# A change to a kernel

A Trainium2 kernel in raw Bass. Each change is traced through the code before it is run; then its result is given, and at the end why.

## The inputs

From the reference program:

~~~python
D_MODEL = 1024
BATCH = 1
SEQ = 512
DEPTH = 2
CHUNK = 64
Q_BLOCK = 128
N_MIXERS = 2
DIFF_HEADS = 8
DIFF_HEAD_DIM = D_MODEL // (2 * DIFF_HEADS)
SB_HEADS = 16
SB_HEAD_DIM = D_MODEL // SB_HEADS
N_GROUPS = 4
EXPERTS_PER_GROUP = 8
N_EXPERTS = N_GROUPS * EXPERTS_PER_GROUP
TOP_K = 2
EXPERT_HIDDEN = D_MODEL // 2
MOE_BLOCK = 128
RMS_EPS = 1e-6
SUBLN_EPS = 1e-5
MEM_LEN = 256
EPS = 1e-6
GLA_HEADS = 4
GLA_DV = 96
GLA_DK = 48
GLA_QK = GLA_HEADS * GLA_DK
GLA_WIDTH = GLA_HEADS * GLA_DV
GLA_GATE_RANK = 16
GLA_TAU = 16.0
GLA_CHUNK = 64
CONV_WIDTH = 256
CONV_K = 3
MLA_HEADS = 6
MLA_NOPE = 64
MLA_ROPE = 32
MLA_V = 64
MLA_Q_RANK = 256
MLA_KV_RANK = 256
MLA_WIDTH = MLA_HEADS * MLA_V
ROPE_BASE = 10000.0
D_MIX = GLA_WIDTH + CONV_WIDTH + MLA_WIDTH
MEM_HEADS = 4
MEM_HEAD_DIM = 128
MEM_INNER = MEM_HEADS * MEM_HEAD_DIM
IN_WIDTH = sum(IN_SPLITS)
_drawn_inputs = setup_inputs
def setup_inputs(seed=0):
    out = dict(first_inputs(seed))
    for name, value in second_inputs(seed + 1).items():
        if name != "x":
            out[name + "_2"] = value
    return out
def setup_inputs(seed=0):
    import zlib
    import numpy as np
    out = dict(_drawn_inputs(seed))
    spreads = {}
    factors = {'norm1_g': 3.373,
     'diff_lambda_k1': 8.0,
     'diff_lambda_q2': 8.0,
     'diff_subln_g': 3.934,
     'router_group_b': 5.185,
     'router_expert_b': 3.932,
     'gla_b_gate_2': 8.0,
     'gla_norm_2': 5.772,
     'mla_q_norm_2': 8.0,
     'mla_kv_norm_2': 8.0,
     'norm_xattn_2': 8.0,
     'norm_mem_2': 8.0,
     'norm_final_2': 2.826}
    for name, (base, spread) in spreads.items():
        noise = np.random.default_rng([zlib.crc32(name.encode()), seed]).standard_normal(out[name].shape)
        drawn = base * np.exp(spread * noise) if base else spread * noise
        out[name] = __import__('jax').numpy.asarray(drawn.astype(out[name].dtype))
    for name, factor in factors.items():
        out[name] = (out[name] * factor).astype(out[name].dtype)
    return out
~~~

## The kernel

This version passes the check below. Parts that the changes do not touch are left out, as marked.

~~~python
import math
from contextlib import ExitStack
import numpy as np
import concourse.bass as bass
from concourse import mybir
F32 = mybir.dt.float32
F32R = mybir.dt.float32r
I32 = mybir.dt.int32
ALU = mybir.AluOpType
ACT = mybir.ActivationFunctionType
AX = mybir.AxisListType.X
P = 128
D = 1024
S = 512
T = S // P
KD = D // P
DEPTH = 2
BANK = 512
BANKS = 8
SLOTS = 4
SLOT = 4096
# ... lines 22 to 24 left out
DIFF_LAMBDA_INIT = 0.8 - 0.6 * math.exp(0.0)
SB_HEADS = 16
HD = 64
# ... lines 28 to 38 left out
MEM = 256
MT = MEM // P
GH, GDK, GDV, CHUNK = 4, 48, 96, 64
GQK, GV = GH * GDK, GH * GDV
CW = 256
MH, NOPE, ROPE, MV = 6, 64, 32, 64
MQ = NOPE + ROPE
RANK = 256
XH, XD = 4, 128
# ... lines 48 to 91 left out
        self.kind, self.arg, self.fill, self.load, self.turn, self.residual = kind, arg, fill, load, turn, residual
        self.scaled, self.grouped, self.tiles_before = scaled, grouped, tiles_before
        self.updates = updates
def attention_steps(heads, ahead, per_head):
    steps = heads * T
    order = [(what, 0) for what in per_head]
    for s in range(steps + ahead + 1):
# ... lines 99 to 104 left out
        if s > ahead:
            order.append(("values", s - ahead - 1))
    return order
# ... lines 108 to 115 stand in the diff
    numbered = [what_s for what_s in diff_order() if what_s[0] != "mod_rest"]
    return {what_s: n for n, what_s in enumerate(numbered)}
def gla_fill(stage, what, h, part=0):
    first = stage.fill + 16
# ... lines 120 to 125 left out
_T0 = 6.28125
_T1 = float(np.float32(np.floor((2 * math.pi - _T0) * 2 ** 20) / 2 ** 20))
# ... lines 128 to 136 stand in the diff
        kinds += [("mod", layer), ("norm", ("first1", layer)), ("qkv", layer),
                  ("diff" if layer == 0 else "stick", layer)]
# ... lines 139 to 143 left out
    for layer in range(DEPTH):
        kinds += [("norm", ("mix", layer)), ("project", layer), ("latent_up", layer), ("latent", layer),
                  ("gla", layer), ("conv", layer), ("mtrans", layer), ("mix_out", layer),
                  ("norm", ("xattn", layer)), ("xq", layer), ("norm", ("mem", layer)), ("xkv", layer),
# ... lines 148 to 161 stand in the diff
    }
    plan, last_reader, fill, seen, residual, updates, scaled, grouped, tiles = [], [], 0, {}, None, 0, 0, 0, 0
    for kind, arg in kinds:
# ... lines 165 to 178 left out
        if kind in ("attn_out", "mix_out", "x_out"):
            residual = ("fills", fill)
        if kind in ("combine", "final"):
# ... lines 182 to 185 left out
def build_program(nc, x, c, norm1_g, norm2_g, ada_w, ada_b, diff_w_in, diff_w_out,
# ... lines 187 to 192 left out
    _, table_at = shape_constants()
    TABLE_WIDTH = tables.shape[1]
    plan, last_reader = plan_stages()
    ctx = ExitStack()
    with ctx:
        def sbuf(name, shape, dtype=F32):
            return ctx.enter_context(nc.sbuf_tensor(name, shape, dtype))
        def semaphore(name):
            return ctx.enter_context(nc.semaphore(name))
# ... lines 202 to 206 left out
        HT, HT_R = twofold("normed_by_feature", [P, KD, S])
        BIGA, BIGA_R = twofold("projections", [P, T * 3136])
        RING, RING_R = twofold("weight_ring", [P, SLOTS, SLOT])
        X = sbuf("residual", [P, T, D])
        GB = sbuf("gates", [P, 2, D])
        SCR, SCR_R = twofold("scratch", [P, 6144])
        CON = sbuf("constants", [P, TABLE_WIDTH])
        COLS = sbuf("columns", [P, 4, KD])
        GCOL = sbuf("gain_columns", [P, 10, KD])
        PS = ctx.enter_context(nc.psum_tensor("banks", [P, BANKS, BANK], F32))
# ... lines 217 to 224 left out
        ones = const("ones")
# ... lines 226 to 230 left out
        LAMV = sbuf("lambda_vectors", [P, 4, HD])
        LAM = sbuf("lambda", [P, 8])
        SUBG = sbuf("subln_gain", [P, 2])
        MODC = sbuf("modulation_columns", [P, 4, KD])
        CCOL = sbuf("condition", [P, 4, KD])
        RW = sbuf("router_weights", [P, KD, GROUPS + EXPERTS])
        RB = sbuf("router_bias", [P, GROUPS + EXPERTS])
        WTS = sbuf("expert_weights", [P, 2, T])
        TABI = sbuf("slot_table", [P, 2, TABLE], I32)
        CTRL = sbuf("block_experts", [1, MAX_BLOCKS + 8], I32)
# ... lines 241 to 251 stand in the diff
        at = table_at["alibi"][0]
# ... lines 253 to 259 stand in the diff
        slot_loaded = [semaphore(f"slot_loaded{n}") for n in range(SLOTS)]
        inputs_in = semaphore("inputs_in")
# ... lines 262 to 264 left out
        def full_wait(eng, n):
            eng.wait_ge(bank_full[n % BANKS], n // BANKS + 1)
        def drained_wait(eng, n):
            eng.wait_ge(bank_drained[n % BANKS], n // BANKS + 1)
        def free_wait(eng, n):
            if n >= BANKS:
                eng.wait_ge(bank_drained[n % BANKS], n // BANKS)
        def loaded_wait(eng, u):
            eng.wait_ge(slot_loaded[u % SLOTS], 16 * (u // SLOTS + 1))
        def bank(n):
            return PS[:, n % BANKS, :]
        def slot(u, width, k=KD):
            return RING[:, u % SLOTS, 0:k * width].rearrange("p (k n) -> p k n", k=k)
        def residual_wait(eng, stage, t=None):
# ... lines 279 to 282 left out
            if how == "updates":
                eng.wait_ge(residual_written, n - T + 1 + tiles[-1])
            else:
                for tile in tiles:
                    drained_wait(eng, n + 2 * tile)
                    drained_wait(eng, n + 2 * tile + 1)
        residual_written = semaphore("residual_written")
        act_prepared = semaphore("act_prepared")
        dve_prepared = semaphore("dve_prepared")
        sumsq_ready = semaphore("sumsq_ready")
        rstd_ready = semaphore("rstd_ready")
        xn_ready = semaphore("xn_ready")
        chunk_high = semaphore("chunk_high")
        chunk_low = semaphore("chunk_low")
        unit_low = semaphore("unit_low")
# ... lines 298 to 304 stand in the diff
        group_normed = semaphore("group_normed")
        negmax_ready = semaphore("negmax_ready")
# ... lines 307 to 346 left out
        late_inputs_in = semaphore("late_inputs_in")
# ... lines 348 to 378 left out
        Y2 = BIGA[:, 0:8192].rearrange("p (j t n) -> p j t n", j=2, t=T)
        PART = SLOT // 2
        PART_AT = [RING[:, n // 2, PART * (n % 2):PART * (n % 2 + 1)] for n in range(2 * SLOTS)]
# ... lines 382 to 392 stand in the diff
        VM = SCR[:, 4608:6144].rearrange("p (t h n) -> p t h n", t=T, h=MH)
        XQT = BIGA[:, 0:2048].rearrange("p (h s) -> p h s", h=XH)
        XKT = BIGA[:, 2048:3072].rearrange("p (h s) -> p h s", h=XH)
# ... lines 396 to 426 left out
        def gate_piece(n):
# ... lines 428 to 430 left out
            first = (GV if j == 1 else 0) + half * width
# ... lines 432 to 462 left out
        def gains(stage):
            which, layer = stage.arg
# ... lines 465 to 470 left out
            return X, T, GCOL[:, {"mix": 4, "xattn": 6}[which] + layer, :], None
        def lane_columns(stage, k):
            if stage.arg[0] == "first2":
# ... lines 474 to 479 stand in the diff
        STICK_AT = [0, 512, 1024, 896]
        STICK_N = [S - P * kt for kt in range(T)]
# ... lines 482 to 484 left out
        def soft_plan(stage):
            if stage.kind == "latent":
                order = attention_steps(MH, AHEAD, ("turn_q", "turn_k"))
                return order, MH, float(MQ) ** -0.5, lambda i: P * (i + 1), MV, GV + CW
            order = attention_steps(XH, AHEAD, ())
            return order, XH, float(XD) ** -0.5, lambda i: MEM, XD, 0
        def by_row(w, n0, n1):
            return w[:, n0:n1].rearrange("(p k) n -> p k n", p=P)
        def by_chunk(w, n0, n1):
            return w[:, n0:n1].rearrange("(k p) n -> p k n", p=P)
        def weight_loads(stage):
            loads = whole_loads(stage)
# ... lines 497 to 505 stand in the diff
            if stage.kind == "attn_out":
                w = diff_w_out[0] if layer == 0 else sb_w_out[0]
                return [(BANK, KD, by_chunk(w, n * BANK, (n + 1) * BANK)) for n in range(2)]
# ... lines 509 to 528 left out
        def product_after(stage, steps=1):
            after = plan[plan.index(stage) + steps]
            return after if after.units else None
# ... lines 532 to 540 stand in the diff
            for n, v in enumerate((diff_lambda_q1, diff_lambda_k1, diff_lambda_q2, diff_lambda_k2)):
                late.append((LAMV[:, n, :], v[0].partition_broadcast(P)))
            for n, g in enumerate((norm1_g, norm2_g, norm_mix_2, norm_xattn_2, norm_mem_2)):
                for layer in range(DEPTH):
                    if n == 1:
                        late.append((GCOL[:, 2 * n + layer, :].rearrange("p (h k) -> p h k", h=2), g[layer].rearrange("(h p k) -> p h k", h=2, p=P)))
                    else:
                        late.append((GCOL[:, 2 * n + layer, :], g[layer].rearrange("(p k) -> p k", p=P)))
            assert (len(first), len(late)) == (N_FIRST, N_LATE)
            for dst, src in first:
# ... lines 551 to 568 stand in the diff
                    by_lane = RW.rearrange("p (h k) n -> p h k n", h=2)
# ... lines 570 to 574 left out
                    sp.dma_start(RB[:, 0:GROUPS], router_group_b[layer].partition_broadcast(P)).then_inc(router_in, 16)
                    sp.dma_start(RB[:, GROUPS:], router_expert_b[layer].rearrange("g e -> (g e)").partition_broadcast(P)).then_inc(router_in, 16)
                if stage.kind == "final":
                    residual_wait(sp, stage)
                    g = final_norm_g if stage.arg == 0 else norm_final_2
                    sp.dma_start(GB[:, 0, :], g.partition_broadcast(P)).then_inc(gain_in, 16)
# ... lines 581 to 585 left out
                if stage.kind == "project":
# ... lines 587 to 590 left out
                    sp.dma_start(GN[:, :], gla_norm_2[layer].partition_broadcast(P)).then_inc(mixer_in, 16)
                    sp.dma_start(CWT[:, :, :], conv_w_2[layer].partition_broadcast(P)).then_inc(mixer_in, 16)
                    sp.dma_start(RG[:, 0, :], mla_q_norm_2[layer].rearrange("(p k) -> p k", p=P)).then_inc(mixer_in, 16)
                    sp.dma_start(RG[:, 1, :], mla_kv_norm_2[layer].rearrange("(p k) -> p k", p=P)).then_inc(mixer_in, 16)
                for n, load in enumerate(weight_loads(stage)):
# ... lines 596 to 599 left out
                    if u == SLOTS:
# ... lines 601 to 613 stand in the diff
                if stage.kind == "experts":
# ... lines 615 to 644 left out
        def _(pe):
            def fill_done(last, n):
                last.then_inc(bank_full[n % BANKS], 1)
            pe.wait_ge(inputs_in, 16 * N_FIRST)
            for stage in plan:
# ... lines 650 to 670 stand in the diff
                        n = f0 + k
                        free_wait(pe, n)
# ... lines 673 to 677 left out
                def unit_ready(i):
                    loaded_wait(pe, u0 + 2 * i + 1)
# ... lines 680 to 694 left out
                if stage.kind == "qkv":
                    for j in range(24):
                        if j % 4 == 0:
                            w_high, w_low = unit_ready(j // 4)
                        cols = slice((j % 4) * P, (j % 4 + 1) * P)
# ... lines 700 to 705 left out
                if stage.kind in ("xq", "xkv"):
                    norm_fill = f0 - KD
                    if stage.kind == "xq":
                        cols, v_tiles = S, 0
                    else:
                        cols, v_tiles = MEM, MT
# ... lines 712 to 721 left out
                    for t in range(v_tiles):
                        n = f0 + XH + t
                        if t == 0:
                            loaded_wait(pe, u0 + 1)
                            w = slot(u0 + 1, BANK)
                        free_wait(pe, n)
# ... lines 728 to 730 left out
                if stage.kind == "diff":
                    for n in range(f0 - BANKS, f0):
                        drained_wait(pe, n)
# ... lines 734 to 745 stand in the diff
                        n = made[what, s]
                        h, i = divmod(s, T)
                        rows = slice(i * P, (i + 1) * P)
                        free_wait(pe, n)
# ... lines 750 to 756 left out
                        if what == "values":
                            drained_wait(pe, made["turned", s])
# ... lines 759 to 814 left out
                if stage.kind in ("attn_out", "mix_out") and stage.units:
                    units = [unit_ready(0)]
                    for t in range(T):
                        cols = slice(t * P, (t + 1) * P)
# ... lines 819 to 935 left out
                if stage.kind in ("latent", "xattn"):
# ... lines 937 to 942 left out
                    made = {what_s: n for n, what_s in enumerate(order, f0)}
# ... lines 944 to 970 left out
                if stage.kind == "gla":
# ... lines 972 to 1004 left out
                    def outputs(h, n):
# ... lines 1006 to 1008 left out
                        for t in range(T):
                            cols = slice(t * GDV, (t + 1) * GDV)
# ... lines 1011 to 1017 left out
                    for h in range(GH):
# ... lines 1019 to 1030 left out
                        for t in range(T):
                            cols = slice(t * P, (t + 1) * P)
# ... lines 1033 to 1051 left out
        def _(act):
            own = [0]
            def settle(instruction):
                own[0] += 1
                instruction.then_inc(act_done, 1)
                act.wait_ge(act_done, own[0])
            def drained(instruction, n):
                instruction.then_inc(bank_drained[n % BANKS], 1)
            def unit_high(stage, i):
                if i == stage.units:
# ... lines 1062 to 1080 stand in the diff
                    src, tiles = (X, T) if stage.kind == "final" else gains(stage)[0:2]
                    if src is not X:
                        act.wait_ge(late_inputs_in, 16 * (N_LATE + stage.arg[1] + 1))
# ... lines 1084 to 1089 left out
                if stage.kind == "norm":
                    _, tiles, gain, shift = gains(stage)
                    if stage.arg[0] == "first2":
                        for t in range(T):
                            act.wait_ge(xn_ready, stage.tiles_before + t + 1)
# ... lines 1095 to 1100 stand in the diff
                            full_wait(act, n)
                            bias = 0.0 if shift is None else shift[:, k:k + 1]
                            drained(act.activation(HT[:, k, 0:tiles * P], bank(n)[:, 0:tiles * P], ACT.Identity, bias=bias, scale=gain[:, k:k + 1]), n)
                        if product_after(stage):
                            drained_wait(act, n)
                            act.copy(HT_HIGH[:, k, :], HT[:, k, :]).then_inc(chunk_high, 1)
# ... lines 1107 to 1120 left out
                if stage.kind == "diff":
                    made = {what_s: f0 + n for what_s, n in diff_fills().items()}
# ... lines 1123 to 1227 left out
                if stage.kind in ("latent", "xattn"):
                    order, heads, scale, span, dv, _ = soft_plan(stage)
                    made = {what_s: n for n, what_s in enumerate(order, f0)}
# ... lines 1231 to 1296 left out
        def _(pool):
            own = [0]
            def settle(instruction):
                own[0] += 1
                instruction.then_inc(pool_done, 1)
                pool.wait_ge(pool_done, own[0])
# ... lines 1303 to 1305 left out
            def silu_piece(stage, n):
                j, t, cols, gate, room = gate_piece(n)
# ... lines 1308 to 1314 left out
            def past_only(buf, done):
                for at in STICK_AT:
# ... lines 1317 to 1332 stand in the diff
                if stage.kind == "latent_up":
                    pool.wait_ge(squares_ready, squares_before(stage) + 1)
# ... lines 1335 to 1399 left out
        def _(dve):
            own = [0]
            def settle(instruction):
                own[0] += 1
                instruction.then_inc(dve_done, 1)
                dve.wait_ge(dve_done, own[0])
            def drained(instruction, n):
                instruction.then_inc(bank_drained[n % BANKS], 1)
            def unit_low_half(stage, i):
# ... lines 1409 to 1411 left out
                loaded_wait(dve, u + 1)
                dve.tensor_tensor(rounded_slot(u, width), slot(u, width), rounded_slot(u + 1, width).bitcast(F32), ALU.subtract).then_inc(unit_low, 1)
            def chunk_low_half(product, k):
                dve.wait_ge(chunk_high, product.splits_before + k + 1)
                dve.tensor_tensor(HT_LOW[:, k, :], HT[:, k, :], HT_HIGH[:, k, :].bitcast(F32), ALU.subtract).then_inc(chunk_low, 1)
            dve.wait_ge(inputs_in, 16 * N_FIRST)
            dve.wait_ge(act_prepared, 1)
# ... lines 1419 to 1465 stand in the diff
                        src_ap, dst = bank(n)[:, 0:tiles * P], HT[:, k, 0:tiles * P]
                        if shift is None:
                            drained(dve.tensor_scalar(dst, src_ap, gain[:, k:k + 1], None, ALU.mult), n)
                        else:
                            drained(dve.tensor_scalar(dst, src_ap, gain[:, k:k + 1], shift[:, k:k + 1], ALU.mult, ALU.add), n)
# ... lines 1471 to 1478 left out
                if stage.kind == "qkv":
# ... lines 1480 to 1487 left out
                    for j in range(1, 8, 2):
                        n = f0 + 16 + j
                        full_wait(dve, n)
                        drained(dve.tensor_copy(V[:, j % T, (j // T) * BANK:(j // T + 1) * BANK], bank(n)), n)
# ... lines 1492 to 1506 stand in the diff
                            if r >= 3:
                                full_wait(dve, made["turned", r - 3])
                            for m in range(2):
                                n = made[f"map{m}", r]
                                full_wait(dve, n)
                                drained(dve.scalar_tensor_tensor(SA(r)[:, m, 0:L], const("alibi")[:, S - L:S], slope, bank(n)[:, 0:L], ALU.mult, ALU.add), n)
                            for m in range(2):
                                drained_wait(dve, made[f"map{m}", r])
                            dve.tensor_reduce(MX[:, r % 3, :], SA(r)[:, :, 0:L], AX, ALU.max, negate=True).then_inc(negmax_ready, 1)
                        s = r - 1
                        if s >= 0:
                            L = P * (s % T + 1)
                            dve.wait_ge(diff_exp, 2 * (s + 1))
                            settle(dve.reciprocal(RCP[:, s % 3, :], SUM[:, s % 3, :]))
                            settle(dve.tensor_tensor(RCP[:, s % 3, 1:2], RCP[:, s % 3, 1:2], LAM[:, 5:6], ALU.mult))
# ... lines 1522 to 1529 stand in the diff
                        if g >= 2:
# ... lines 1531 to 1556 left out
                if stage.kind in ("otrans", "mtrans", "xtrans"):
                    for c in range(1, XH if stage.kind == "xtrans" else KD, 2):
                        n = f0 + c
                        full_wait(dve, n)
                        if stage.kind == "otrans":
                            drained(dve.tensor_scalar(HT[:, c, :], bank(n), SUBG[:, 1:2], None, ALU.mult), n)
                        else:
                            drained(dve.tensor_copy(HT[:, c, :], bank(n)), n)
                        if product_after(stage):
                            chunk_low_half(product_after(stage), c - 1)
                            chunk_low_half(product_after(stage), c)
# ... lines 1568 to 1575 stand in the diff
                            cols = slice(half * BANK, (half + 1) * BANK)
                            full_wait(dve, n)
                            if stage.kind == "attn_out":
                                gated_y = SCR[:, 5120 + half * BANK:5120 + (half + 1) * BANK]
                                settle(dve.tensor_tensor(gated_y, bank(n), GB[:, 0, cols], ALU.mult))
                                drained(dve.tensor_tensor(X[:, t, cols], X[:, t, cols], gated_y, ALU.add), n)
                            else:
                                drained(dve.tensor_tensor(X[:, t, cols], X[:, t, cols], bank(n), ALU.add), n)
# ... lines 1584 to 1635 left out
                    settle(dve.tensor_tensor(RT("first"), RT("upto"), RT("nblocks"), ALU.subtract))
                    settle(dve.scalar_tensor_tensor(RT("first"), RT("first"), EXPERTS - 1.0, const("iota")[:, 0:EXPERTS], ALU.add, ALU.subtract))
# ... lines 1638 to 1675 left out
                if stage.kind == "experts":
                    s = blocks[layer]
                    gain, shift = COLS[:, 3, :], COLS[:, 2, :]
                    turned = PS[:, 0, :].rearrange("p (j h s) -> p j h s", j=4, h=2)
# ... lines 1680 to 1915 left out
~~~

## The check

Each version is built for the chip and then run in the instruction-level simulator with its race detector on. The run must end, and the outputs must be finite and agree with the reference within bounds. A version can fail by a data race, a semaphore race, a deadlock, NaN or inf, wrong values, a read of memory that it has not written, or a refusal by the build. The simulator fills memory that was never written with NaN and refuses most reads of bytes that still belong to an earlier tile.

## Change 1, to the kernel above

~~~diff
--- before.py
+++ after.py
@@ -108,8 +108,8 @@
 def diff_order():
     order = []
     for what, s in attention_steps(DIFF_HEADS, AHEAD, ()):
-        if what == "turned" and s < 2 * MOD_CHUNKS:
-            order += [("mod_rest" if s % 2 else "mod", s // 2)]
+        if what == "turned" and s % MOD_EVERY in (MOD_FROM, MOD_FROM + 1) and s // MOD_EVERY < MOD_GROUPS - 1:
+            order += [("mod" if s % MOD_EVERY == MOD_FROM else "mod_rest", s // MOD_EVERY + 1)]
         order += [("map0", s), ("map1", s)] if what == "scores" else [(what, s)]
     return order
 def diff_fills():
@@ -128,9 +128,12 @@
 TURN = (_T0, _T1, 2 * math.pi - _T0 - _T1)
 PI_BELOW = 3.1415925
 AHEAD = 2
-MOD_CHUNKS = 6 * D // BANK
+MOD_CHUNKS = 4
+MOD_GROUPS = DEPTH * 6 * D // (MOD_CHUNKS * BANK)
+MOD_EVERY = 6
+MOD_FROM = 4
 N_FIRST = 3
-N_LATE = 3 + 4 + 10
+N_LATE = 2 + 4 + 10
 def plan_stages():
     kinds = []
     for layer in range(DEPTH):
@@ -148,14 +151,14 @@
                   ("xattn", layer), ("xtrans", layer), ("x_out", layer)]
     kinds += [("final", 1)]
     fills = {
-        "mod": 13, "norm": KD, "qkv": 24, "diff": len(diff_fills()), "stick": 0, "otrans": KD,
+        "mod": 1, "norm": KD, "qkv": 24, "diff": len(diff_fills()), "stick": 0, "otrans": KD,
         "attn_out": 8, "route": 3, "experts": 0, "combine": 0, "final": 0,
         "project": len(IN_CHUNKS) * T, "latent_up": 4 + 4 * T, "latent": MH * (2 + 3 * T),
         "gla": 8 + GH * 6, "conv": 2, "mtrans": KD, "mix_out": 8,
         "xq": XH, "xkv": XH + MT, "xattn": 3 * XH * T, "xtrans": XH, "x_out": 8,
     }
     readers = {
-        "mod": list(range(MOD_CHUNKS)), "diff": [diff_fills()["mod", j] for j in range(MOD_CHUNKS)], "attn_out": [6, 7],
+        "diff": [diff_fills()["mod", g] for g in range(1, MOD_GROUPS) for _ in range(MOD_CHUNKS)], "attn_out": [6, 7],
         "qkv": [T * j + T - 1 for j in range(3 * D // BANK)],
         "project": [T * j + T - 1 for j in range(len(IN_CHUNKS))], "latent_up": [3 + 2 * T, 3 + 4 * T],
         "mix_out": [6, 7], "xq": [XH - 1], "xkv": [XH - 1, XH + MT - 1], "x_out": [7],
@@ -241,11 +244,11 @@
         ROWS_IN = sbuf("block_rows_in", [P, 1], I32)
         TICK = sbuf("carrier", [P, 1], I32)
         ROWS_OUT = sbuf("block_rows_out", [P, 1], I32)
-        COS = sbuf("rope_cos", [P, T, ROPE // 2])
-        SIN = sbuf("rope_sin", [P, T, ROPE // 2])
+        ROPES = sbuf("rope_tables", [P, 5, T, ROPE // 2])
+        COS, SIN, ANGLE = ROPES[:, 0], ROPES[:, 1], ROPES[:, 2:5]
+        CB = ROPES.rearrange("p a t n -> p (a t n)")[:, 0:KD * 32].rearrange("p (k n) -> p k n", k=KD)
         POSI = sbuf("positions", [P, T], I32)
         POSF = sbuf("positions_float", [P, T])
-        ANGLE = sbuf("rope_steps", [P, 3, T, ROPE // 2])
         SIN_T = [ANGLE[:, n] for n in range(3)]
         GW = LAMV[0:32].rearrange("p a n -> p (a n)")[:, 0:GQK]
         GN = RW[:, :, :].rearrange("p k n -> p (k n)")[:, 0:GDV]
@@ -253,7 +256,7 @@
         CWT = CON[:, at:at + 3 * CW].rearrange("p (j n) -> p j n", j=3)
         RG = sbuf("rank_gains", [P, 2, 2])
         xn_d = nc.dram_tensor("xn_rows", [S, D], F32, kind="Internal").ap()
-        mod_d = nc.dram_tensor("second_modulation", [1, 6 * D], F32, kind="Internal").ap()
+        mod_d = nc.dram_tensor("modulation", [DEPTH, 6 * D], F32, kind="Internal").ap()
         y_d = nc.dram_tensor("y_rows", [2 * S, D], F32, kind="Internal").ap()
         bank_full = [semaphore(f"bank_full{n}") for n in range(BANKS)]
         bank_drained = [semaphore(f"bank_drained{n}") for n in range(BANKS)]
@@ -298,7 +301,7 @@
         bias_row_in = [semaphore(f"bias_row_in{n}") for n in range(2)]
         mod_stored = [semaphore(f"mod_stored{n}") for n in range(2)]
         mod_columns_in = semaphore("mod_columns_in")
-        mod_gates_in = semaphore("mod_gates_in")
+        mod_weights_and_gates_in = semaphore("mod_weights_and_gates_in")
         squares_ready = semaphore("squares_ready")
         group_sums = semaphore("group_sums")
         group_rstd = semaphore("group_rstd")
@@ -382,11 +385,9 @@
         PART_AT += [buf.rearrange("p a n -> p (a n)")[:, PART * n:PART * (n + 1)] for buf in (HT, XN) for n in range(2)]
         xn_halves = xn_d.rearrange("s (h n) -> (s h) n", h=2)
         y_halves = y_d.rearrange("s (h n) -> (s h) n", h=2)
-        MODROW = HT[0:1, :, :].rearrange("p (q a) n -> p q (a n)", a=2)
-        ADAB = BIGA[0:1, 6144:12288]
-        MOD_ROW = [SCR[0:1, 4096 + BANK * n:4096 + BANK * (n + 1)] for n in range(2)]
-        BIAS_ROW = [SCR[0:1, 5120 + BANK * n:5120 + BANK * (n + 1)] for n in range(2)]
-        CB = BIGA[:, 0:1024].rearrange("p (k n) -> p k n", k=KD)
+        MOD_ROW = [SCR[:, 4096 + BANK * n:4096 + BANK * (n + 1)] for n in range(2)]
+        BIAS_ROW = [SCR[:, 5120 + BANK * n:5120 + BANK * (n + 1)] for n in range(2)]
+        FIRST_ADA = [buf[:, n:n + SLOT].rearrange("p (k n) -> p k n", k=KD) for buf, n in ((BIGA, 0), (BIGA, SLOT), (BIGA, 2 * SLOT), (SCR, 0))]
         MEMT = BIGA[:, 4096:6144].rearrange("p (t n) -> p t n", t=MT)
         QM = SCR[:, 0:2304].rearrange("p (t h n) -> p t h n", t=T, h=MH)
         KM = SCR[:, 2304:4608].rearrange("p (t h n) -> p t h n", t=T, h=MH)
@@ -474,6 +475,10 @@
                 h, j = divmod(k, KD // 2)
                 return slice(BANK * h + j, BANK * (h + 1), KD // 2)
             return slice(k, D, KD)
+        def mod_group(g):
+            return g // 3, slice(g % 3 * MOD_CHUNKS * BANK, (g % 3 + 1) * MOD_CHUNKS * BANK)
+        def group_stored(eng, g):
+            eng.wait_ge(mod_stored[g % 2], 16 * (g // 2 + 1))
         def stick_view(g):
             b = 3 * (g % 2)
             return PS[:, b:b + 3, :].rearrange("p b n -> p (b n)")
@@ -497,9 +502,9 @@
             return [load for unit in loads for load in (unit, None)] if stage.units else loads
         def whole_loads(stage):
             layer = stage.arg
-            if (stage.kind, layer) == ("mod", 0) or stage.kind == "diff":
-                w = ada_w[1 if stage.kind == "diff" else 0]
-                return [(BANK, KD, by_row(w, n * BANK, (n + 1) * BANK)) for n in range(MOD_CHUNKS)]
+            if stage.kind == "diff":
+                return [(BANK, KD, by_row(ada_w[mod_group(g)[0]], n, n + BANK)) for g in range(1, MOD_GROUPS)
+                        for n in range(mod_group(g)[1].start, mod_group(g)[1].stop, BANK)]
             if stage.kind == "qkv":
                 w = diff_w_in[0] if layer == 0 else sb_w_in[0]
                 return [(BANK, KD, by_row(w, n * BANK, (n + 1) * BANK)) for n in range(6)]
@@ -532,9 +537,12 @@
         block = ctx.enter_context(nc.Block())
         @block.sync
         def _(sp):
-            first = [(CCOL[:, 0, :], c[0].rearrange("(p k) -> p k", p=P)), (ADAB, ada_b[0:1, :]), (CON[:, :], tables)]
+            def bias_rows(g):
+                layer, cols = mod_group(g)
+                for j, n in enumerate(range(cols.start, cols.stop, BANK)):
+                    sp.dma_start(BIAS_ROW[g % 2][32 * j:32 * (j + 1), :], ada_b[layer, n:n + BANK].partition_broadcast(32)).then_inc(bias_row_in[g % 2], 16)
+            first = [(CCOL[:, 0, :], c[0].rearrange("(p k) -> p k", p=P)), (X[:, :, :], x[0].rearrange("(t p) n -> p t n", p=P)), (CON[:, :], tables)]
             late = [
-                (X[:, :, :], x[0].rearrange("(t p) n -> p t n", p=P)),
                 (SUBG[:, 0:1], diff_subln_g[0].rearrange("(p k) -> p k", p=P)),
                 (POSI[:, :], positions_2[0].rearrange("(t p) -> p t", p=P)),
             ]
@@ -551,18 +559,26 @@
                 sp.dma_start(dst, src).then_inc(inputs_in, 16)
             for stage in plan:
                 layer = stage.arg
-                if stage.kind == "mod" and layer == 1:
-                    for stored_rows in mod_stored:
-                        sp.wait_ge(stored_rows, 16 * MOD_CHUNKS // 2)
-                    for q, part in enumerate((0, 1, 3, 4)):
-                        columns, row = MODC[:, q, :], mod_d[0, part * D:(part + 1) * D]
+                def modulation_columns(layer, quarters):
+                    for q, part in quarters:
+                        columns, row = MODC[:, q, :], mod_d[layer, part * D:(part + 1) * D]
                         if q < 2:
                             sp.dma_start(columns, row.rearrange("(p k) -> p k", p=P)).then_inc(mod_columns_in, 16)
                         else:
                             sp.dma_start(columns.rearrange("p (h k) -> p h k", h=2), row.rearrange("(h p k) -> p h k", h=2, p=P)).then_inc(mod_columns_in, 16)
+                def modulation_gates(layer):
+                    for which, part in enumerate((2, 5)):
+                        sp.dma_start(GB[:, which, :], mod_d[layer, part * D:(part + 1) * D].partition_broadcast(P)).then_inc(mod_weights_and_gates_in, 16)
+                if stage.kind == "mod" and layer == 0:
+                    for n in range(MOD_CHUNKS):
+                        sp.dma_start(FIRST_ADA[n], by_row(ada_w[0], n * BANK, (n + 1) * BANK)).then_inc(mod_weights_and_gates_in, 16)
+                    bias_rows(0)
+                if stage.kind == "mod" and layer == 1:
+                    for g in range(3, MOD_GROUPS):
+                        group_stored(sp, g)
+                    modulation_columns(1, ((0, 0), (1, 1), (2, 3), (3, 4)))
                     residual_wait(sp, stage)
-                    for which, part in enumerate((2, 5)):
-                        sp.dma_start(GB[:, which, :], mod_d[0, part * D:(part + 1) * D].partition_broadcast(P)).then_inc(mod_gates_in, 16)
+                    modulation_gates(1)
                 if stage.kind == "attn_out":
                     if layer:
                         drained_wait(sp, plan[[p.kind for p in plan].index("route")].fill)
@@ -601,13 +617,23 @@
                         with nc.allow_non_contiguous_dma(reason="a few positions"):
                             for late_dst, late_src in late:
                                 sp.dma_start(late_dst, late_src).then_inc(late_inputs_in, 16)
-                    if stage.kind == "diff":
-                        if n >= 2:
-                            drained_wait(sp, stage.fill + diff_fills()["mod", n - 2])
-                        sp.dma_start(BIAS_ROW[n % 2], ada_b[1:2, n * BANK:(n + 1) * BANK]).then_inc(bias_row_in[n % 2], 16)
+                        group_stored(sp, 0)
+                        modulation_columns(0, ((0, 0), (1, 1)))
+                    if stage.kind == "diff" and n % MOD_CHUNKS == 0:
+                        g = n // MOD_CHUNKS + 1
+                        if g == 2:
+                            drained_wait(sp, plan[0].fill)
+                        if g > 2:
+                            drained_wait(sp, stage.fill + diff_fills()["mod", g - 2])
+                        bias_rows(g)
                     if u >= SLOTS:
                         full_wait(sp, last_reader[u - SLOTS])
                     sp.dma_start(slot(u, width, k), src).then_inc(slot_loaded[u % SLOTS], 16)
+                if stage.kind == "diff":
+                    for g in (1, 2):
+                        group_stored(sp, g)
+                    modulation_columns(0, ((2, 3), (3, 4)))
+                    modulation_gates(0)
                 if stage.kind == "xq":
                     sp.wait_ge(mixed, 3 * (stage.turn + 1))
                     sp.dma_start(MEMT, mem_2[0].rearrange("(t p) n -> p t n", p=P)).then_inc(late_inputs_in, 16)
@@ -650,21 +676,12 @@
                 f0, u0, layer = stage.fill, stage.load, stage.arg
                 if stage.kind == "mod" and layer == 0:
                     pe.wait_ge(dve_prepared, 1)
-                    for n in range(12):
-                        free_wait(pe, f0 + n)
-                        loaded_wait(pe, u0 + n)
-                        w = slot(u0 + n, BANK)
-                        for k in range(KD):
-                            pe.matmul(bank(f0 + n), CB[:, k, :], w[:, k, :], start=k == 0, stop=False)
-                        fill_done(pe.matmul(bank(f0 + n), ones[0:1, :], ADAB[:, n * BANK:(n + 1) * BANK], start=False, stop=True), f0 + n)
-                    fc = f0 + 12
-                    free_wait(pe, fc)
-                    for q, part in enumerate((0, 1, 3, 4)):
-                        drained_wait(pe, f0 + 2 * part)
-                        drained_wait(pe, f0 + 2 * part + 1)
-                        for k in range(KD):
-                            last = pe.matmul(bank(fc)[:, q * KD + k:q * KD + k + 1], MODROW[0:1, q, slice(k, D, KD) if q < 2 else slice(BANK * (k // 4) + k % 4, BANK * (k // 4 + 1), 4)], ones[0:1, 0:1], start=True, stop=True)
-                    fill_done(last, fc)
+                    free_wait(pe, f0)
+                    pe.wait_ge(mod_weights_and_gates_in, 16 * MOD_CHUNKS)
+                    for k in range(KD):
+                        for n in range(MOD_CHUNKS):
+                            last = pe.matmul(bank(f0)[32 * n:32 * (n + 1), :], CB[:, k, :], FIRST_ADA[n][:, k, :], start=k == 0, stop=k == KD - 1, skip_group_check=True)
+                    fill_done(last, f0)
                 if stage.kind == "norm":
                     _, tiles, _, _ = gains(stage)
                     for k in range(KD):
@@ -734,12 +751,15 @@
                     made = {what_s: f0 + n for what_s, n in diff_fills().items()}
                     for what, s in diff_order():
                         if what in ("mod", "mod_rest"):
-                            n, u = made["mod", s], u0 + s
+                            n, u = made["mod", s], u0 + MOD_CHUNKS * (s - 1)
                             if what == "mod":
                                 free_wait(pe, n)
-                                loaded_wait(pe, u)
+                                for m in range(MOD_CHUNKS):
+                                    loaded_wait(pe, u + m)
                             for k in range(0, KD // 2) if what == "mod" else range(KD // 2, KD):
-                                last = pe.matmul(bank(n)[0:1, :], CCOL[:, 2, k:k + 1], slot(u, BANK)[:, k, :], start=k == 0, stop=k == KD - 1)
+                                for m in range(MOD_CHUNKS):
+                                    last = pe.matmul(bank(n)[32 * m:32 * (m + 1), :], CB[:, k, :], slot(u + m, BANK)[:, k, :], start=k == 0, stop=k == KD - 1,
+                                                     skip_group_check=True)
                             if what == "mod_rest":
                                 fill_done(last, n)
                             continue
@@ -1062,19 +1082,14 @@
                     return
                 u, width = stage.load + 2 * i, unit_width(stage, i)
                 loaded_wait(act, u)
-                full_wait(act, last_reader[u + 1 - SLOTS])
+                if u + 1 >= SLOTS:
+                    full_wait(act, last_reader[u + 1 - SLOTS])
                 act.copy(rounded_slot(u + 1, width), slot(u, width)).then_inc(slot_loaded[(u + 1) % SLOTS], 16)
             act.wait_ge(inputs_in, 16 * N_FIRST)
             act.activation(CCOL[:, 1, :], CCOL[:, 0, :], ACT.Exp, scale=-1.0).then_inc(act_prepared, 1)
             for stage in plan:
                 f0, layer = stage.fill, stage.arg
-                if stage.kind == "mod" and layer == 0:
-                    for q, part in enumerate((0, 1, 3, 4)):
-                        for half in range(2):
-                            n = f0 + 2 * part + half
-                            full_wait(act, n)
-                            drained(act.copy(MODROW[:, q, half * BANK:(half + 1) * BANK], bank(n)[0:1, :]), n)
-                    act.wait_ge(late_inputs_in, 16 * N_LATE)
+                if stage.kind == "qkv" and layer == 0:
                     act.wait_ge(dve_prepared, 2)
                     act.activation(LAM[:, 2:4], LAM[:, 0:2], ACT.Exp).then_inc(act_prepared, 1)
                 if stage.kind in ("norm", "final"):
@@ -1095,6 +1110,8 @@
                             act.dma_start(xn_d[t * P:(t + 1) * P, :], XN[:, t, :]).then_inc(xn_stored, 16)
                     if product_after(stage):
                         unit_high(product_after(stage), 0)
+                    if stage.arg == ("first1", 0):
+                        act.wait_ge(dve_prepared, 3)
                     for k in range(KD):
                         n = f0 + k
                         if k % 2 == 0:
@@ -1317,16 +1334,22 @@
                     diagonal = buf[:, at:at + P]
                     last = pool.affine_select(out=diagonal, in_=diagonal, compare_op=ALU.is_gt, fill=0.0, base=0, pattern=[[1, P]], channel_multiplier=-1)
                 last.then_inc(done, 1)
+            def store_group(g):
+                layer, cols = mod_group(g)
+                pool.dma_start(mod_d[layer, cols].rearrange("(j n) -> j n", j=MOD_CHUNKS), MOD_ROW[g % 2][0:P:32, :]).then_inc(mod_stored[g % 2], 16)
             pool.wait_ge(inputs_in, 16 * N_FIRST)
             for stage in plan:
                 layer = stage.arg
                 if stage.kind in ("norm", "final"):
                     pool.wait_ge(sumsq_ready, stage.scaled + 1)
                     rstd(T if stage.kind == "final" else gains(stage)[1], D, 1e-6, rstd_ready)
+                if stage.kind == "norm" and stage.arg == ("first1", 0):
+                    drained_wait(pool, plan[0].fill)
+                    store_group(0)
                 if stage.kind == "diff":
-                    for j in range(MOD_CHUNKS):
-                        drained_wait(pool, stage.fill + diff_fills()["mod", j])
-                        pool.dma_start(mod_d[0:1, j * BANK:(j + 1) * BANK], MOD_ROW[j % 2]).then_inc(mod_stored[j % 2], 16)
+                    for g in range(1, MOD_GROUPS):
+                        drained_wait(pool, stage.fill + diff_fills()["mod", g])
+                        store_group(g)
                 if stage.kind == "otrans":
                     pool.wait_ge(group_sums, 1)
                     rstd(T * DIFF_HEADS, P, 1e-5, group_rstd)
@@ -1419,47 +1442,41 @@
             settle(dve.tensor_scalar_add(CCOL[:, 2, :], CCOL[:, 1, :], 1.0))
             settle(dve.reciprocal(CCOL[:, 3, :], CCOL[:, 2, :]))
             settle(dve.tensor_tensor(CCOL[:, 2, :], CCOL[:, 3, :], CCOL[:, 0, :], ALU.mult))
-            dve.tensor_copy(CB, CCOL[:, 2, :].unsqueeze(2).to_broadcast([P, KD, P])).then_inc(dve_prepared, 1)
-            dve.wait_ge(late_inputs_in, 16 * N_LATE)
-            settle(dve.tensor_tensor(LAMV[:, 0, :], LAMV[:, 0, :], LAMV[:, 1, :], ALU.mult))
-            settle(dve.tensor_tensor(LAMV[:, 2, :], LAMV[:, 2, :], LAMV[:, 3, :], ALU.mult))
-            dve.reduce_sum(LAM[:, 0:1], LAMV[:, 0, :], AX)
-            dve.reduce_sum(LAM[:, 1:2], LAMV[:, 2, :], AX).then_inc(dve_prepared, 1)
-            settle(dve.tensor_scalar(SUBG[:, 1:2], SUBG[:, 0:1], 1.0 - DIFF_LAMBDA_INIT, None, ALU.mult))
+            dve.tensor_copy(CB, CCOL[:, 2, :].unsqueeze(2).to_broadcast([P, KD, 32])).then_inc(dve_prepared, 1)
             for stage in plan:
                 f0, layer = stage.fill, stage.arg
-                if stage.kind == "mod" and layer == 0:
-                    for which, part in enumerate((2, 5)):
-                        for half in range(2):
-                            n = f0 + 2 * part + half
-                            full_wait(dve, n)
-                            drained(dve.tensor_copy(GB[:, which, half * BANK:(half + 1) * BANK], bank(n)), n)
-                    dve.wait_ge(act_prepared, 2)
-                    settle(dve.tensor_tensor(LAM[:, 4:5], LAM[:, 3:4], LAM[:, 2:3], ALU.subtract))
-                    settle(dve.tensor_scalar_add(LAM[:, 5:6], LAM[:, 4:5], -DIFF_LAMBDA_INIT))
-                    full_wait(dve, f0 + 12)
-                if stage.kind == "mod":
-                    cols = bank(f0 + 12)[:, 0:4 * KD].rearrange("p (q k) -> p q k", q=4)
-                    if layer == 1:
-                        dve.wait_ge(mod_columns_in, 64)
-                        cols = MODC
-                    dve.tensor_copy(COLS[:, 0, :], cols[:, 0, :])
-                    dve.tensor_copy(COLS[:, 2, :], cols[:, 2, :])
-                    dve.scalar_tensor_tensor(COLS[:, 1, :], cols[:, 1, :], 1.0, GCOL[:, layer, :], ALU.add, ALU.mult)
-                    last = dve.scalar_tensor_tensor(COLS[:, 3, :], cols[:, 3, :], 1.0, GCOL[:, 2 + layer, :], ALU.add, ALU.mult)
-                    if layer == 0:
-                        drained(last, f0 + 12)
-                        drained_wait(dve, f0 + 12)
-                    else:
-                        settle(last)
+                def shift_and_gain(layer, q):
+                    dve.tensor_copy(COLS[:, q, :], MODC[:, q, :])
+                    return dve.scalar_tensor_tensor(COLS[:, q + 1, :], MODC[:, q + 1, :], 1.0, GCOL[:, q + layer, :], ALU.add, ALU.mult)
+                if stage.kind == "mod" and layer == 1:
+                    dve.wait_ge(mod_columns_in, 128)
+                    shift_and_gain(1, 0)
+                    settle(shift_and_gain(1, 2))
+                if stage.kind == "norm" and stage.arg == ("first2", 0):
+                    dve.wait_ge(mod_columns_in, 64)
+                    settle(shift_and_gain(0, 2))
                 if stage.kind == "norm":
                     src, tiles, gain, shift = gains(stage)
                     dve.wait_ge(rstd_ready, stage.scaled + 1)
                     for t in range(tiles):
                         dve.tensor_scalar(XN[:, t, :], src[:, t, :], RSTD[:, t:t + 1], None, ALU.mult).then_inc(xn_ready, 1)
                     product = product_after(stage)
+                    if stage.arg == ("first1", 0):
+                        full_wait(dve, plan[0].fill)
+                        dve.wait_ge(bias_row_in[0], 16 * MOD_CHUNKS)
+                        drained(dve.tensor_tensor(MOD_ROW[0], bank(plan[0].fill), BIAS_ROW[0], ALU.add), plan[0].fill)
+                        dve.wait_ge(late_inputs_in, 16 * N_LATE)
+                        settle(dve.tensor_tensor(LAMV[:, 0, :], LAMV[:, 0, :], LAMV[:, 1, :], ALU.mult))
+                        settle(dve.tensor_tensor(LAMV[:, 2, :], LAMV[:, 2, :], LAMV[:, 3, :], ALU.mult))
+                        dve.reduce_sum(LAM[:, 0:1], LAMV[:, 0, :], AX)
+                        dve.reduce_sum(LAM[:, 1:2], LAMV[:, 2, :], AX).then_inc(dve_prepared, 1)
+                        settle(dve.tensor_scalar(SUBG[:, 1:2], SUBG[:, 0:1], 1.0 - DIFF_LAMBDA_INIT, None, ALU.mult))
                     if product:
                         unit_low_half(product, 0)
+                    if stage.arg == ("first1", 0):
+                        dve.wait_ge(mod_columns_in, 32)
+                        shift_and_gain(0, 0).then_inc(dve_prepared, 1)
+                        dve.wait_ge(dve_prepared, 3)
                     for k in range(1, KD, 2):
                         n = f0 + k
                         full_wait(dve, n)
@@ -1492,15 +1509,19 @@
                 if stage.kind == "diff":
                     made = {what_s: f0 + n for what_s, n in diff_fills().items()}
                     steps = DIFF_HEADS * T
+                    dve.wait_ge(act_prepared, 2)
+                    settle(dve.tensor_tensor(LAM[:, 4:5], LAM[:, 3:4], LAM[:, 2:3], ALU.subtract))
+                    settle(dve.tensor_scalar_add(LAM[:, 5:6], LAM[:, 4:5], -DIFF_LAMBDA_INIT))
                     for r in range(steps + 1):
-                        j = (r - AHEAD - 2) // 2
-                        if r % 2 == 0 and 0 <= j < MOD_CHUNKS:
-                            n = made["mod", j]
+                        g, at_step = divmod(r - AHEAD - 2 - MOD_FROM, MOD_EVERY)
+                        g += 1
+                        if at_step == 0 and 1 <= g < MOD_GROUPS:
+                            n = made["mod", g]
                             full_wait(dve, n)
-                            dve.wait_ge(bias_row_in[j % 2], 16 * (j // 2 + 1))
-                            if j >= 2:
-                                dve.wait_ge(mod_stored[j % 2], 16 * (j // 2))
-                            drained(dve.tensor_tensor(MOD_ROW[j % 2], bank(n)[0:1, :], BIAS_ROW[j % 2], ALU.add), n)
+                            dve.wait_ge(bias_row_in[g % 2], 16 * MOD_CHUNKS * (g // 2 + 1))
+                            if g >= 2:
+                                group_stored(dve, g - 2)
+                            drained(dve.tensor_tensor(MOD_ROW[g % 2], bank(n), BIAS_ROW[g % 2], ALU.add), n)
                         if r < steps:
                             h, i = divmod(r, T)
                             L, slope = P * (i + 1), 2.0 ** (-8.0 * (h + 1) / DIFF_HEADS)
@@ -1522,8 +1543,8 @@
                             settle(dve.tensor_scalar(SA(s)[:, 0, 0:L], SA(s)[:, 0, 0:L], RCP[:, s % 3, 0:1], None, ALU.mult))
                             dve.scalar_tensor_tensor(SA(s)[:, 0, 0:L], SA(s)[:, 1, 0:L], RCP[:, s % 3, 1:2], SA(s)[:, 0, 0:L], ALU.mult, ALU.add).then_inc(diff_ready, 1)
                 if stage.kind == "otrans":
-                    for stored_rows in mod_stored:
-                        dve.wait_ge(stored_rows, 16 * MOD_CHUNKS // 2)
+                    for g in range(MOD_GROUPS - 2, MOD_GROUPS):
+                        group_stored(dve, g)
                 if stage.kind == "stick":
                     def clamp(g):
                         dve.wait_ge(z_full, g + 1)
@@ -1568,8 +1589,8 @@
                     if product_after(stage):
                         unit_low_half(product_after(stage), 1)
                 if stage.kind in ("attn_out", "mix_out", "x_out"):
-                    if stage.kind == "attn_out" and layer == 1:
-                        dve.wait_ge(mod_gates_in, 32)
+                    if stage.kind == "attn_out":
+                        dve.wait_ge(mod_weights_and_gates_in, 16 * MOD_CHUNKS + 32 * (layer + 1))
                     for t in range(T):
                         for half in range(2):
                             n = f0 + 2 * t + half
~~~

### Trace

1. Hunks in order.
- `diff_order`: mod entries move to `s % 6` in (4, 5), groups 1 to 5.
- Constants: 4 chunks per group, 6 groups, `N_LATE` 16.
- `plan_stages`: mod has 1 fill; the "mod" readers go; diff readers become 4 per group.
- Allocation: `CB` overlays `ROPES`; `mod_d` becomes [2, 6144].
- Semaphore renamed; `MOD_ROW` and `BIAS_ROW` use 128 partitions; `FIRST_ADA` lies in BIGA and SCR.
- Helpers `mod_group` and `group_stored`; diff loads.
- SP: X joins `first`; bias rows, columns and gates are loaded per layer.
- PE: both mod products use 32-partition column tiles.
- ACT: a guard in `unit_high`, moved waits.
- Pool: `store_group`.
- DVE: early work moves into norm; diff and attn_out waits change.

2. Counts. `DEPTH * 6 * D // (4 * 512)` = 12288/2048 = 6. `late` holds 2+4+10 = 16 and `first` holds 3, so the assert holds. X now counts in `inputs_in`; PE, ACT, Pool and DVE all wait `16 * N_FIRST`, so ACT's lost `late_inputs_in` wait costs X nothing. ACT's later use of `GCOL` follows DVE's late wait through `dve_prepared` 3.

3. Space. `ROPES` is 5*4*16 = 320 words, exactly the old 64+64+192. `CB` takes 256 of them. BIGA has 4*3136 = 12544 words and `FIRST_ADA` ends at 12288; the fourth block is SCR 0:4096, below `MOD_ROW` at 4096 and `BIAS_ROW` at 5120:6144. No overlap among these.

4. First mod product. `free_wait(pe, f0)` with f0 = 0 is empty. The four weight DMAs give 64, and PE waits 64; `dve_prepared` 1 covers `CB`. Each product has K=128, M=32, N=512, with output at partition 0, 32, 64 or 96. The Trainium skill's TensorE page names those as the column-tile starts. Does one `start` clear another chunk's bits? The skill's PSUM page limits the clear to the quadrants written, so the four groups are independent. All 128 output partitions get written before DVE reads them.

5. Could BIGA or SCR be overwritten under PE? Norm fills 1 to 8 are issued after the mod product, and matmuls complete in order. Anything that waits on a norm or qkv bank is thus after the last read of `FIRST_ADA`. ACT's square pass in lines 1084-1089 is left out; its scratch output is unseen and is not guessed.

6. Bank 0 is used by fill 0 and fill 8 (norm k=7). PE waits `bank_drained[0] >= 1` before fill 8. DVE makes that drain after the XN loop and before its odd k loop. It needs full 0, from PE's mod product on SP's opening weight DMAs, and `bias_row_in[0]` 64, from SP's opening DMAs, so there is no cycle.

7. Start-up cycle through SP? qkv loads u=0 and u=2 have no wait. At u=4, which is a real load in the alternating list, SP issues the late loads, then waits `group_stored(0)`, then loads columns. DVE adds group 0 before waiting for late inputs; Pool signals `rstd_ready`, waits drained 0 and stores. DVE then needs unit 0: ACT's `unit_high` at u=0 skips the missing reader because 1 < 4. It then waits columns 32 and signals `dve_prepared` 3, which ACT awaits after unit 0. Every arrow points forward.

8. `COLS`. `shift_and_gain(0, 0)` writes COLS 0 and 1 with `GCOL[layer]`; q=2 writes 2 and 3 with `GCOL[2+layer]`, as before. The increment sits on the second instruction of an in-order engine. At `first2` the result is settled before XN is made, so consumers reached through `xn_ready` are later.

9. Diff schedule. Pairs fall at s = 4/5, 10/11, 16/17, 22/23, 28/29 for g = 1..5. DVE drains at r = 8, 14, 20, 26, 32, and `range(33)` reaches 32. For g=1 the mod fill n is followed by turned 4, values 3, map 7 (two), turned 5, values 4, map0 of 8, then map1 of 8 at n+8. That needs the drain at r=8, which itself needs `mod_rest` just before turned 5 and the bias rows of g=1. For g=5, n+8 is values 29; turned 30 needs step 30, finished at r=31, and the drain opens r=32. No stall.

10. Weight slots and bias. Group g reads u0+4(g-1) through +3, each in its own slot; the next group waits the full count of the previous. `bias_row_in`: g=0 and 1 wait 64, g=2 and 3 wait 128, g=4 and 5 wait 192. SP issues bias g=2 after drain 0 and bias g=3 after drain 1, so each buffer's reader has finished.

11. `mod_stored`: g=0,1 reach 16, g=2,3 reach 32, g=4,5 reach 48. DVE writes `MOD_ROW` for g only after `group_stored(g-2)`. Could SP's wait for 16 on group 1 be met by store 3? Store 3 follows DVE's wait on 16, so it cannot arrive early. Parts 2 and 3 lie in g=1, parts 4 and 5 in g=2, and SP awaits both.

12. Columns reach 32, 64, 128; gates reach 64, 96, 128, matching `16 * MOD_CHUNKS + 32 * (layer + 1)`. Layer 1's column loads overwrite `MODC` 2:4, which DVE read at layer 0's `first2`; SP has the route and experts stages between. Some of those SP waits are left out; SP's position in program order is after the expert work, and it is the waits there that have to order it after DVE's read.

13. `MOD_ROW[g % 2][0:P:32, :]` steps dim 0 over partitions 0, 32, 64, 96, giving [4, 512] against [4, 512] of `mod_d`. The DMA rule on partitions in dim 0 is kept.

14. `CB` is read until g=5 in diff. Do rope writes come earlier? The printed pre-loop code of ACT, Pool and DVE contains none; rope belongs to the second program's MLA stages. The writing lines are left out.

15. LAM: `dve_prepared` 2 precedes ACT's Exp in qkv, and `act_prepared` 2 precedes DVE's subtract at diff. `SUBG` is settled in norm, before otrans.

16. No printed line fails. The riskiest new access is PE's read of `FIRST_ADA` and `CB` in shared storage; `pe.wait_ge(mod_weights_and_gates_in, 16 * MOD_CHUNKS)` and PE's ordered fills close the printed part. The remaining doubt is ACT's norm scratch and where rope starts. A pass is forecast.

Verdict before the run: it passes the check (chance of passing: 77 in 100).

### Result

The version passed the check.

## Why change 1 passed

A near version failed with a semaphore race:

~~~text
SemaphoreRace: SP (I-315) increments semaphore 138:modulation_in from 160 to 176 and is not ordered after DVE (I-11677)'s wait for it >= 160, which can be met by SP (I-310) (incremented it to 112), SP (I-311) (incremented it to 128), SP (I-312) (incremented it to 144), SP (I-313) (incremented it to 160) and also by SP (I-311) (incremented it to 128), SP (I-312) (incremented it to 144), SP (I-313) (incremented it to 160) and this update: on hardware the wait may pass after either.
~~~

From that version to this one (the hunks that bear on the fault; 2 others are left out):

~~~diff
--- before.py
+++ after.py
@@ -299,8 +299,8 @@
         chunk_low = semaphore("chunk_low")
         unit_low = semaphore("unit_low")
-        first_ada_in = semaphore("first_ada_in")
         bias_row_in = [semaphore(f"bias_row_in{n}") for n in range(2)]
         mod_stored = [semaphore(f"mod_stored{n}") for n in range(2)]
-        modulation_in = semaphore("modulation_in")
+        mod_columns_in = semaphore("mod_columns_in")
+        mod_weights_and_gates_in = semaphore("mod_weights_and_gates_in")
         squares_ready = semaphore("squares_ready")
         group_sums = semaphore("group_sums")
@@ -564,13 +564,13 @@
                         columns, row = MODC[:, q, :], mod_d[layer, part * D:(part + 1) * D]
                         if q < 2:
-                            sp.dma_start(columns, row.rearrange("(p k) -> p k", p=P)).then_inc(modulation_in, 16)
+                            sp.dma_start(columns, row.rearrange("(p k) -> p k", p=P)).then_inc(mod_columns_in, 16)
                         else:
-                            sp.dma_start(columns.rearrange("p (h k) -> p h k", h=2), row.rearrange("(h p k) -> p h k", h=2, p=P)).then_inc(modulation_in, 16)
+                            sp.dma_start(columns.rearrange("p (h k) -> p h k", h=2), row.rearrange("(h p k) -> p h k", h=2, p=P)).then_inc(mod_columns_in, 16)
                 def modulation_gates(layer):
                     for which, part in enumerate((2, 5)):
-                        sp.dma_start(GB[:, which, :], mod_d[layer, part * D:(part + 1) * D].partition_broadcast(P)).then_inc(modulation_in, 16)
+                        sp.dma_start(GB[:, which, :], mod_d[layer, part * D:(part + 1) * D].partition_broadcast(P)).then_inc(mod_weights_and_gates_in, 16)
                 if stage.kind == "mod" and layer == 0:
                     for n in range(MOD_CHUNKS):
-                        sp.dma_start(FIRST_ADA[n], by_row(ada_w[0], n * BANK, (n + 1) * BANK)).then_inc(first_ada_in, 16)
+                        sp.dma_start(FIRST_ADA[n], by_row(ada_w[0], n * BANK, (n + 1) * BANK)).then_inc(mod_weights_and_gates_in, 16)
                     bias_rows(0)
                 if stage.kind == "mod" and layer == 1:
@@ -1450,9 +1450,9 @@
                     return dve.scalar_tensor_tensor(COLS[:, q + 1, :], MODC[:, q + 1, :], 1.0, GCOL[:, q + layer, :], ALU.add, ALU.mult)
                 if stage.kind == "mod" and layer == 1:
-                    dve.wait_ge(modulation_in, 160)
+                    dve.wait_ge(mod_columns_in, 128)
                     shift_and_gain(1, 0)
                     settle(shift_and_gain(1, 2))
                 if stage.kind == "norm" and stage.arg == ("first2", 0):
-                    dve.wait_ge(modulation_in, 64)
+                    dve.wait_ge(mod_columns_in, 64)
                     settle(shift_and_gain(0, 2))
                 if stage.kind == "norm":
@@ -1591,5 +1591,5 @@
                 if stage.kind in ("attn_out", "mix_out", "x_out"):
                     if stage.kind == "attn_out":
-                        dve.wait_ge(modulation_in, 96 * (layer + 1))
+                        dve.wait_ge(mod_weights_and_gates_in, 16 * MOD_CHUNKS + 32 * (layer + 1))
                     for t in range(T):
                         for half in range(2):
~~~

The place that could most easily have broken is the counting of layer 1's modulation loads. SP issues four column loads, then `residual_wait(sp, stage)`, then two gate loads. In the near version all six raised `modulation_in`, from 96 to 160 for the columns and to 192 for the gates, while DVE waited for 160 before reading `MODC`.

The message names SP I-315, which takes the semaphore from 160 to 176: by the count, likely the first gate load. It is ordered neither after DVE's wait nor after the column loads' increments that the wait counts, so three column loads (I-311 to I-313) plus that one could meet 160 with I-310 outstanding. `residual_wait` does not order SP after DVE's wait.

Here the columns alone raise `mod_columns_in`. Layer 0 gives 32 and then 64, layer 1 gives 128. No column load follows, so `dve.wait_ge(mod_columns_in, 128)` needs all eight, and a gate load cannot stand in. The gates raise `mod_weights_and_gates_in`, which attn_out awaits at 96 and 128.

The deciding rule comes from the message: a wait must not be satisfiable by different sets of increments. The Trainium skill's DMA page warns likewise that two DMAs in flight on one semaphore can fill each other's count.

On a chip. No chip run of this version is shown, and a pass in the simulator leaves that open.

The trace in hindsight. Step 12 comes nearest to the deciding point: its totals, columns 32, 64, 128 and gates 64, 96, 128, recount correctly. It never asks whether a gate load can meet the column wait, a question step 11 does ask of `mod_stored`. Step 16 names `FIRST_ADA` and `CB` as the riskiest access and so passes over the semaphore split. Steps 5, 12 and 14 rest partly on left-out lines (ACT's norm scratch, SP waits before layer 1, the rope writers), and step 9 assumes an order of `attention_steps` that is partly left out. The pass settles those doubts for the simulator only.

To carry over. When loads for different readers share one DMA semaphore, check for each wait whether a later load, ordered neither after that wait nor after the loads it counts, could supply part of its count; right totals are not enough.
